# A change to a kernel

A Trainium2 kernel in Tile for eight cores. Each change is traced through the code before it is run; then its result is given, and at the end why.

## The inputs

From the reference program:

~~~python
D_MODEL = 2048
BATCH = 1
SEQ = 256
DEPTH = 1
N_MIXERS = 2
N_A = (DEPTH + N_MIXERS - 1) // N_MIXERS
N_B = DEPTH // N_MIXERS
HEAD_DIM = 64
N_MAPS = D_MODEL // HEAD_DIM
DA_HEADS = N_MAPS // 2
DA_VDIM = 2 * HEAD_DIM
SW_Q_HEADS = N_MAPS
SW_KV_HEADS = 4
SW_WINDOW = 128
BLOCK = 128
NUM_BUCKETS = 32
MAX_DISTANCE = 128
D_FF = 5632
CONV_WIDTH = 3
EPS = 1e-6
kernel_name = "hybrid_diffattn_swa_sink_convffn"
_drawn_inputs = setup_float32
def setup_float32(seed: int = 0) -> dict:
    key = jax.random.key(0)
    ks = jax.random.split(key, 23)
    def nrm(k, shape, scale):
        return jax.random.normal(k, shape, jnp.float32) * scale
    da_w = 2 * DA_HEADS * 2 * HEAD_DIM + DA_HEADS * DA_VDIM
    sw_w = (SW_Q_HEADS + 2 * SW_KV_HEADS) * HEAD_DIM
    return {
        "x": nrm(ks[0], (BATCH, SEQ, D_MODEL), 1.0),
        "rel_table": nrm(ks[1], (NUM_BUCKETS, N_MAPS), 0.5),
        "attn_norm_g": 1.0 + nrm(ks[2], (DEPTH, D_MODEL), 0.02),
        "ffn_norm_g": 1.0 + nrm(ks[3], (DEPTH, D_MODEL), 0.02),
        "da_w_qkv": nrm(ks[4], (N_A, D_MODEL, da_w), D_MODEL ** -0.5),
        "da_w_o": nrm(ks[5], (N_A, DA_HEADS * DA_VDIM, D_MODEL), (DA_HEADS * DA_VDIM) ** -0.5),
        "da_q_gain": 1.0 + nrm(ks[6], (N_A, HEAD_DIM), 0.02),
        "da_k_gain": 1.0 + nrm(ks[7], (N_A, HEAD_DIM), 0.02),
        "da_lam_q1": nrm(ks[8], (N_A, HEAD_DIM), 0.1),
        "da_lam_k1": nrm(ks[9], (N_A, HEAD_DIM), 0.1),
        "da_lam_q2": nrm(ks[10], (N_A, HEAD_DIM), 0.1),
        "da_lam_k2": nrm(ks[11], (N_A, HEAD_DIM), 0.1),
        "da_sub_gain": 1.0 + nrm(ks[12], (N_A, DA_VDIM), 0.02),
        "sw_w_qkv": nrm(ks[13], (N_B, D_MODEL, sw_w), D_MODEL ** -0.5),
        "sw_w_o": nrm(ks[14], (N_B, SW_Q_HEADS * HEAD_DIM, D_MODEL), (SW_Q_HEADS * HEAD_DIM) ** -0.5),
        "sw_q_gain": 1.0 + nrm(ks[15], (N_B, HEAD_DIM), 0.02),
        "sw_k_gain": 1.0 + nrm(ks[16], (N_B, HEAD_DIM), 0.02),
        "sw_sinks": nrm(ks[17], (N_B, SW_Q_HEADS), 1.0),
        "ffn_w_in": nrm(ks[18], (DEPTH, D_MODEL, 2 * D_FF), D_MODEL ** -0.5),
        "ffn_conv_w": nrm(ks[19], (DEPTH, CONV_WIDTH, 2 * D_FF), CONV_WIDTH ** -0.5),
        "ffn_conv_b": nrm(ks[20], (DEPTH, 2 * D_FF), 0.02),
        "ffn_w_out": nrm(ks[21], (DEPTH, D_FF, D_MODEL), D_FF ** -0.5),
    }
def setup_float32(seed=0):
    import zlib
    import numpy as np
    out = dict(_drawn_inputs(seed))
    spreads = {}
    factors = {'ffn_norm_g': 4.816,
     'da_q_gain': 3.904,
     'da_k_gain': 4.201,
     'da_lam_k1': 8.0,
     'da_lam_q2': 8.0,
     'da_sub_gain': 4.448,
     'ffn_conv_b': 4.697}
    for name, (base, spread) in spreads.items():
        noise = np.random.default_rng([zlib.crc32(name.encode()), seed]).standard_normal(out[name].shape)
        drawn = base * np.exp(spread * noise) if base else spread * noise
        out[name] = __import__('jax').numpy.asarray(drawn.astype(out[name].dtype))
    for name, factor in factors.items():
        out[name] = (out[name] * factor).astype(out[name].dtype)
    return out
def setup_inputs():
    return {k: jnp.asarray(v).astype(jnp.bfloat16) for k, v in setup_float32(0).items()}
~~~

## The kernel

This version passes the check below.

~~~python
import numpy as np
import ml_dtypes
import concourse.bass as bass
import concourse.tile as tile
from concourse import mybir
BF = mybir.dt.bfloat16
F32 = mybir.dt.float32
F16 = mybir.dt.float16
ACTF = mybir.ActivationFunctionType
ALU = mybir.AluOpType
AX = mybir.AxisListType
EPS = 1e-6
LAM_INIT = 0.2
GROUPS = [list(range(8))]
OUTSTANDING = 5
def input_shard_spec():
    ax = ("core_a", "core_b", "hbm")
    return {
        "rel_table": (None, ax),
        "ffn_norm_g": (None, ax),
        "da_w_o": (None, None, ax),
        "ffn_w_out": (None, None, ax),
    }
def _onehot_rev():
    d = 255 - np.arange(256)
    df = np.maximum(d, 1).astype(np.float32)
    large = 16 + (np.log(df / np.float32(16)) / np.float32(np.log(8.0)) * np.float32(16)).astype(np.int32)
    b = np.where(d < 16, d, np.minimum(large, 31))
    oh = np.zeros((32, 256), np.float32)
    oh[b, np.arange(256)] = 1.0
    return oh.astype(ml_dtypes.bfloat16)
def kernel(tc, ins, outs):
    nc = tc.nc
    out = outs[0]
    x = ins["x"]
    wqkv = ins["da_w_qkv"]
    w_in = ins["ffn_w_in"]
    act = nc.scalar.activation
    mm = nc.tensor.matmul
    SYNC = mybir.DependencyInfo(mybir.DependencyClass.Sync, mybir.DependencyReason.DATA)
    from contextlib import ExitStack
    with ExitStack() as es:
        sb = es.enter_context(tc.sbuf_pool(name="sb", bufs=1))
        wk2 = es.enter_context(tc.sbuf_pool(name="wk2", bufs=3))
        wp = es.enter_context(tc.sbuf_pool(name="wp", bufs=3))
        psz = es.enter_context(tc.psum_pool(name="psz", bufs=1))
        ps = es.enter_context(tc.psum_pool(name="ps", bufs=7))
        def bank(shape, dtype, name):
            return ps.tile(shape, dtype, name=name, tag="m")
        o_all = [[sb.tile([128, 8, 128], BF, name=f"o_all{t}{h}") for h in range(2)] for t in range(2)]
        h_all = [[sb.tile([128, 8, 128], BF, name=f"h_all{t}{cb}") for cb in range(2)] for t in range(2)]
        ssq_pad = [sb.tile([128, 256], BF, name=f"ssq_pad{t}") for t in range(2)]
        ssq_all = [t_[0:8, :] for t_ in ssq_pad]
        a_all = [[sb.tile([128, 8, 128], BF, name=f"a_all{j}_{t}") for t in range(2)] for j in range(5)]
        a_half = [sb.tile([128, 4, 128], BF, name=f"a_half_{t}") for t in range(2)]
        FIN = ((0, 0, 256), (1, 0, 192), (1, 192, 256))
        fin = [sb.tile([128, 8, 256], BF, name=f"fin{t}") for t in range(2)]
        landing = [fin[t][:, :, c0:c1] for t, c0, c1 in FIN]
        shared = [*o_all[0], *o_all[1], *h_all[0], *h_all[1], *ssq_all, *[b for a in a_all for b in a], *a_half]
        cc = es.enter_context(
            tc.collective(replica_groups=GROUPS, sems=len(shared) + len(FIN), shared_outs=[t[:] for t in shared] + [t[:] for t in fin])
        )
        sem_of = {id(t): s for t, s in zip(shared, cc.sems)}
        def gather_ap(s, dst, src, pattern="R p f -> S p R f", **kw):
            inc = cc.remote_dma_broadcast_einops(dst, src, remote_sem=s, repeat=pattern, **kw)
            cc.wait_inc(s, inc, acquire=[dst])
        def gather(dst, src, *args, **kw):
            gather_ap(sem_of[id(dst)], dst[:], src, *args, **kw)
        es.enter_context(tc.manual_schedule(engines={mybir.EngineType.PE, mybir.EngineType.SP, mybir.EngineType.Activation, mybir.EngineType.DVE}))
        ones = sb.tile([128, 256], BF, name="ones")
        nc.vector.memset(ones[:], 1.0)
        ident = sb.tile([128, 128], BF, name="ident")
        nc.gpsimd.memset(ident[:], 0.0)
        nc.gpsimd.affine_select(out=ident[:], in_=ident[:], compare_op=ALU.not_equal, fill=1.0, base=0, pattern=[[-1, 128]], channel_multiplier=1)
        anti = sb.tile([128, 128], BF, name="anti")
        nc.gpsimd.memset(anti[:], 0.0)
        nc.gpsimd.affine_select(out=anti[:], in_=anti[:], compare_op=ALU.not_equal, fill=1.0, base=-127, pattern=[[1, 128]], channel_multiplier=1)
        rows1 = sb.tile([32, 128], BF, name="rows1")
        nc.vector.memset(rows1[:], 0.0)
        zt = psz.tile([128, 512], F32, name="zt", tag="z")
        def warm(n, cols=256):
            for _ in range(n):
                mm(zt[:, 0:cols], lhsT=ones[:, 0:128], rhs=ones[:, 0:cols], start=True, stop=True)
        nc.scalar.dma_start(out=rows1[0:16, :], in_=ins["attn_norm_g"][0, :].rearrange("(k p) -> k p", p=128))
        stream = []
        gate = []
        def load(dst, src):
            d = nc.sync.dma_start(out=dst, in_=src)
            if len(stream) >= OUTSTANDING:
                tc.add_manual_dep(d.ins, stream[-OUTSTANDING].ins.name, SYNC, reason="pace the weight stream")
            for g in gate:
                tc.add_manual_dep(d.ins, g.ins.name, SYNC, reason="leave the DMA engines to the exchange")
            stream.append(d)
        x_sb = [sb.tile([128, 2048], BF, name=f"x{t}") for t in range(2)]
        wq_sb, wk_sb, wv_sb = [wp.tile([128, 16, 256], BF, name=n, tag="w") for n in ("wq", "wk", "wv")]
        def load_x(t, hf):
            load(x_sb[t][:, hf * 1024:(hf + 1) * 1024], x[0, t * 128:(t + 1) * 128, hf * 1024:(hf + 1) * 1024])
        load_x(0, 0)
        stream.append(nc.scalar.dma_start(out=x_sb[0][:, 1024:], in_=x[0, 0:128, 1024:]))
        rel_sb = sb.tile([32, 4], BF, name="rel_sb")
        nc.scalar.dma_start(out=rel_sb[:], in_=ins["rel_table"][:, :])
        oh_d = nc.inline_tensor(_onehot_rev(), name="onehot_rev")
        oh = sb.tile([32, 256], BF, name="oh")
        nc.scalar.dma_start(out=oh[:], in_=oh_d[:, :])
        nc.scalar.preload_act_table_set("natural_log_exp_and_others")
        pid = nc.sync.partition_id()
        def load_w(w_sb, base, cs=range(4), kn_=4):
            for c in cs:
                load(
                    w_sb[:, c * kn_:(c + 1) * kn_, :],
                    wqkv[0, c * kn_ * 128:(c + 1) * kn_ * 128, bass.ds(pid * 256 + base, 256)].rearrange("(k p) n -> p k n", p=128),
                )
        gr_d = nc.dram_tensor("gr_scratch", [4, 384], BF)
        gr_sb = sb.tile([4, 384], BF, name="gr_sb")
        btoe = sb.tile([128, 4, 256], BF, name="btoe")
        xs = sb.tile([128, 2, 256], BF, name="xs")
        winH = sb.tile([128, 16, 128], BF, name="winH")
        wo_sb = sb.tile([128, 16, 256], BF, name="wo")
        wo_v = ins["da_w_o"][0].rearrange("(k p) n -> p k n", p=128)
        winA = sb.tile([128, 16, 512], BF, name="winA")
        winB = sb.tile([128, 16, 896], BF, name="winB")
        w_in_v = w_in[0].rearrange("(k p) n -> p k n", p=128)
        wout_t = [wp.tile([128, 16, 256], BF, name=f"wout{j}", tag="w") for j in range(3)]
        wout_sb = [wout_t[j // 2][:, (j % 2) * 8:(j % 2) * 8 + 8, :] for j in range(5)]
        wouth_sb = wout_t[2][:, 8:12, :]
        w_out_v = ins["ffn_w_out"][0].rearrange("(r c) n -> c r n", c=704)
        def weights():
            for c in range(4):
                yield wo_sb[:, c * 4:(c + 1) * 4, :], wo_v[:, c * 4:(c + 1) * 4, :]
            for w_sb, off, n, width in ((winA, 0, 4, 256), (winB, 256, 2, 448)):
                for k in range(0, 16, n):
                    for g in range(2):
                        yield w_sb[:, k:k + n, g * width:(g + 1) * width], w_in_v[:, k:k + n, bass.ds(pid * 704 + g * 5632 + off, width)]
            for j in range(5):
                for q in range(2):
                    yield wout_sb[j][:, q * 4:(q + 1) * 4], w_out_v[j * 128:(j + 1) * 128, q * 4:(q + 1) * 4]
                    if j < 4:
                        r = j * 2 + q
                        yield wouth_sb[r * 16:(r + 1) * 16], ins["ffn_w_out"][0, r * 704 + 640:(r + 1) * 704].rearrange("(a p) n -> p a n", a=4)
        rest = weights()
        def load_next(n):
            for _, (dst, src) in zip(range(n), rest):
                load(dst, src)
        load_w(wq_sb, 0)
        rows1b = sb.tile([32, 128], BF, name="rows1b")
        nc.gpsimd.memset(rows1b[:], 0.0)
        for k, nm in ((0, "da_q_gain"), (1, "da_k_gain")):
            nc.gpsimd.dma_start(out=rows1b[k:k + 1, :].rearrange("o (t d) -> o t d", t=2), in_=ins[nm][0:1, :].unsqueeze(1).broadcast_to([1, 2, 64]))
        nc.gpsimd.dma_start(out=rows1b[2:3, :], in_=ins["da_sub_gain"][0:1, :])
        nc.gpsimd.dma_start(out=rows1b[3:5, :], in_=ins["ffn_norm_g"][0, :].rearrange("(k p) -> k p", p=128))
        lam_in = sb.tile([1, 4, 64], BF, name="lam_in")
        for k, nm in enumerate(("da_lam_q1", "da_lam_k1", "da_lam_q2", "da_lam_k2")):
            nc.gpsimd.dma_start(out=lam_in[:, k, :], in_=ins[nm][0:1, :])
        gpid = nc.gpsimd.partition_id()
        rows2 = sb.tile([64, 128], BF, name="rows2")
        nc.vector.memset(rows2[:], 0.0)
        cw, cb_ = ins["ffn_conv_w"], ins["ffn_conv_b"]
        for g in range(2):
            for tap in range(3):
                nc.gpsimd.dma_start(out=rows2[g * 20 + tap * 5: g * 20 + tap * 5 + 5, :], in_=cw[0, tap, bass.ds(gpid * 704 + g * 5632, 640)].rearrange("(j c) -> j c", c=128))
            nc.gpsimd.dma_start(out=rows2[g * 20 + 15:g * 20 + 20, :], in_=cb_[0, bass.ds(gpid * 704 + g * 5632, 640)].rearrange("(j c) -> j c", c=128))
            nc.gpsimd.dma_start(out=rows2[40:43, g * 64:(g + 1) * 64], in_=cw[0, :, bass.ds(gpid * 704 + g * 5632 + 640, 64)])
            nc.gpsimd.dma_start(out=rows2[43:44, g * 64:(g + 1) * 64], in_=cb_[0:1, bass.ds(gpid * 704 + g * 5632 + 640, 64)])
        bones = sb.tile([128, 128], BF, name="bones")
        nc.vector.memset(bones[:], 0.0)
        nc.vector.memset(bones[0:64, 0:64], 1.0 / 64)
        nc.vector.memset(bones[64:128, 64:128], 1.0 / 64)
        ones_s = sb.tile([128, 128], BF, name="ones_s")
        nc.vector.memset(ones_s[:], 1.0 / 2048)
        eps_t = sb.tile([128, 2], F32, name="eps_t")
        nc.vector.memset(eps_t[:, 0:1], EPS)
        nc.vector.memset(eps_t[:, 1:2], EPS * EPS)
        ones_v = sb.tile([128, 128], BF, name="ones_v")
        nc.vector.memset(ones_v[:], 1.0 / 128)
        nc.vector.memset(gr_sb[:], -1e30)
        ones_1 = sb.tile([1, 128], F32, name="ones_1")
        nc.vector.memset(ones_1[:], 1.0)
        conv_in = [sb.tile([128, 258], BF, name=f"conv_in{i}") for i in range(11)]
        for t_ in conv_in:
            nc.vector.memset(t_[:, 0:2], 0.0)
        cols1 = sb.tile([128, 32], F32, name="cols1")
        xT = [sb.tile([128, 16, 128], BF, name=f"xT{t}") for t in range(2)]
        scr = sb.tile([128, 1024], BF, name="scr")
        ssq4 = sb.tile([128, 2, 2], F32, name="ssq4")
        msx = sb.tile([128, 2], F32, name="msx")
        rx = sb.tile([128, 2], F32, name="rx")
        emx = sb.tile([128, 2, 128], BF, name="emx")
        def x_tr(t, c):
            pt = bank([128, 4, 128], BF, "pt")
            for k in range(4):
                nc.tensor.transpose(pt[:, k, :], x_sb[t][:, (c * 4 + k) * 128:(c * 4 + k + 1) * 128], ident[:])
            return pt
        def x_ev(t, c, pt, on_act):
            if on_act:
                for k in range(4):
                    act(xT[t][:, c * 4 + k, :], pt[:, k, :], ACTF.Copy, scale=cols1[:, c * 4 + k:c * 4 + k + 1])
            else:
                nc.vector.tensor_tensor(xT[t][:, c * 4:(c + 1) * 4, :], pt[:], cols1[:, c * 4:(c + 1) * 4].unsqueeze(2).broadcast_to([128, 4, 128]), ALU.mult)
        def x_squares(t, hfs=(0, 1)):
            for hf in hfs:
                act(scr[:], x_sb[t][:, hf * 1024:(hf + 1) * 1024], ACTF.Square, accum_out=ssq4[:, hf, t:t + 1])
        scr2 = sb.tile([128, 1280], BF, name="scr2")
        def x_squares_act1():
            act(scr[:, 0:768], x_sb[1][:, 0:768], ACTF.Square, accum_out=ssq4[:, 0, 1:2])
        def x_squares_dve1():
            xs_ = x_sb[1][:, 768:]
            nc.vector.tensor_tensor_reduce(scr2[:], xs_, xs_, 1.0, 0.0, ALU.mult, ALU.add, ssq4[:, 1, 1:2])
        def x_stats(t):
            c = slice(t, t + 1)
            nc.vector.tensor_scalar(msx[:, c], ssq4[:, 0, c], ssq4[:, 1, c], 1.0 / 2048, ALU.add, ALU.mult)
            nc.vector.tensor_scalar(emx[:, t, :], ones[:, 0:128], msx[:, c], EPS, ALU.mult, ALU.mult)
        def rsqrt(dst, src, eps=EPS):
            act(dst, src, ACTF.Ln, bias=eps_t[:, 0:1] if eps == EPS else eps_t[:, 1:2])
            act(dst, dst, ACTF.Exp, scale=-0.5)
        def proj(dst, w_sb, t, kts):
            for kt in kts:
                for h in range(2):
                    mm(dst[:, h, :], lhsT=w_sb[:, kt, h * 128:(h + 1) * 128], rhs=xT[t][:, kt, :], start=kt == 0 and h == 0, stop=kt == 15 and h == 1)
        pvv = [None, None]
        def proj_v(t, kts):
            for kt in kts:
                mm(pvv[t][:], lhsT=xT[t][:, kt, :], rhs=wv_sb[:, kt, :], start=kt == 0, stop=kt == 15)
        v_sb = [sb.tile([128, 256], BF, name=f"v_sb{t}") for t in range(2)]
        def v_copy(t):
            act(v_sb[t][:], pvv[t][:], ACTF.Copy, scale=rx[:, t:t + 1])
        class Norm:
            def __init__(self, acc, t, gain, nm):
                self.acc, self.t, self.gain, self.nm = acc, t, gain, nm + str(t)
            def square(self):
                self.sq = sb.tile([128, 2, 128], BF, name="sq" + self.nm)
                act(self.sq[:], self.acc[:], ACTF.Square)
            def var(self):
                self.pv = bank([128, 2, 128], F32, "pv" + self.nm)
                mm(self.pv[:], lhsT=bones[:], rhs=self.sq[:], start=True, stop=False)
                for h in range(2):
                    mm(self.pv[:, h, :], lhsT=emx[:, self.t, :], rhs=ident[:], start=False, stop=h == 1)
            def rstd(self):
                self.rs = sb.tile([128, 2, 128], F32, name="rs" + self.nm)
                rsqrt(self.rs[:], self.pv[:], EPS * EPS)
            def scale(self, rev=False):
                n_ = sb.tile([128, 2, 128], F16, name="n" + self.nm)
                nc.vector.scalar_tensor_tensor(n_[:, :, ::-1] if rev else n_[:], self.acc[:], gains[:, self.gain:self.gain + 1], self.rs[:], ALU.mult, ALU.mult)
                return n_
        qn, kn = [None, None], [None, None]
        sc = [None, None]
        def scores(b):
            sc[b] = [bank([128, 2, 128 * (b + 1)], F32, f"s{b}_{m}") for m in range(2)]
            for h in range(2):
                for kb in range(b + 1):
                    for m in range(2):
                        r = slice(m * 64, m * 64 + 64)
                        mm(sc[b][m][:, h, kb * 128:(kb + 1) * 128], lhsT=qn[b][r, h, :], rhs=kn[kb][r, h, :], start=h == 0 and kb == 0, stop=h == 1 and kb == b)
        nsc = [sb.tile([128, 4, 128 * (b + 1)], F32, name=f"nsc{b}") for b in range(2)]
        zsum = [sb.tile([128, 4], F32, name=f"zsum{b}") for b in range(2)]
        nmax = [sb.tile([128, 4], F32, name=f"nmax{b}") for b in range(2)]
        zr = [sb.tile([128, 4], F32, name=f"zr{b}") for b in range(2)]
        pe = [sb.tile([128, 4, 128 * (b + 1)], BF, name=f"pe{b}") for b in range(2)]
        dg = [sb.tile([128, 4, 128], BF, name=f"dg{b}") for b in range(2)]
        def row_max(b, hs=(0, 1)):
            for h in hs:
                for m in range(2):
                    c = m * 2 + h
                    nc.vector.tensor_tensor_reduce(nsc[b][:, c, :], sc[b][m][:, h, :], btoe[:, 2 * h + m, 128 * (1 - b):256], -1.0, 3.0e38, ALU.add, ALU.min, nmax[b][:, c:c + 1])
        def exps(b):
            for h in range(2):
                for m in range(2):
                    c = m * 2 + h
                    act(pe[b][:, c, :], nsc[b][:, c, :], ACTF.Exp, scale=-1.0, bias=nmax[b][:, c:c + 1], accum_out=zsum[b][:, c:c + 1])
        def diags(b, h):
            nc.vector.reciprocal(zr[b][:, h:4:2], zsum[b][:, h:4:2])
            if h == 0:
                nc.vector.tensor_scalar(dg[b][:, h, :], anti[:], zr[b][:, h:h + 1], None, ALU.mult)
            else:
                act(dg[b][:, h, :], anti[:], ACTF.Copy, scale=zr[b][:, h:h + 1])
            nc.vector.tensor_scalar(dg[b][:, 2 + h, :], anti[:], zr[b][:, 2 + h:3 + h], nlam[:], ALU.mult, ALU.mult)
        po = [None, None]
        aT = [sb.tile([128, 2, b + 1, 128], BF, name=f"aT{b}") for b in range(2)]
        oT = [sb.tile([128, 2, 128], BF, name=f"oT{b}") for b in range(2)]
        ors = [sb.tile([128, 2, 128], F32, name=f"ors{b}") for b in range(2)]
        osq = [sb.tile([128, 2, 128], BF, name=f"osq{b}") for b in range(2)]
        pas = [[None, None], [None, None]]
        def combine_h(b, h):
            pa = bank([128, b + 1, 128], F32, f"pa{b}{h}")
            for kb in range(b + 1):
                for m in range(2):
                    mm(pa[:, kb, :], lhsT=pe[b][:, 2 * m + h, kb * 128:(kb + 1) * 128], rhs=dg[b][:, 2 * m + h, :], start=m == 0 and kb == 0, stop=m == 1 and kb == b)
            pas[b][h] = pa
        def copy_h(b, h):
            nc.vector.tensor_copy(aT[b][:, h], pas[b][h][:])
        def attend(b):
            po[b] = bank([128, 2, 128], F32, f"po{b}")
            for h in range(2):
                for kb in range(b + 1):
                    mm(po[b][:, h, :], lhsT=v_sb[kb][:, h * 128:(h + 1) * 128], rhs=aT[b][:, h, kb, :], start=kb == 0, stop=kb == b)
            act(osq[b][:], po[b][:], ACTF.Square)
        pov_ = [None, None]
        def sub_var(b):
            pov_[b] = bank([128, 2, 128], F32, f"pov{b}")
            mm(pov_[b][:], lhsT=ones_v[:], rhs=osq[b][:], start=True, stop=True)
        def sub_norm(b):
            pov = pov_[b]
            for h in range(2):
                rsqrt(ors[b][:, h, :], pov[:, h, :])
                g = nc.vector.scalar_tensor_tensor(oT[b][:, h, :], po[b][:, h, :], gains[:, 2:3], ors[b][:, h, :], ALU.mult, ALU.mult)
                gather(o_all[b][h], oT[b][:, h, :])
            gate.append(g)
        hT = [sb.tile([128, 2, 128], BF, name=f"hT{t}") for t in range(2)]
        hsq = [sb.tile([128, 2, 128], BF, name=f"hsq{t}") for t in range(2)]
        gains = sb.tile([128, 8], F32, name="gains")
        def o_rhs(t, kt):
            return o_all[t][kt % 2][:, kt // 2, :]
        def h_rhs(t, kt):
            return h_all[t][kt % 2][:, kt // 2, :]
        def out_proj(t, mids=(), between=None):
            ph = [bank([128, 128], F32, f"ph{t}{cb}") for cb in range(2)]
            for cb in range(2):
                mm(ph[cb][:], lhsT=xs[:, t, cb * 128:(cb + 1) * 128], rhs=ident[:], start=True, stop=False)
            for i in range(2):
                for cb in range(2):
                    if i * 2 + cb in mids:
                        mids[i * 2 + cb]()
                    for r in range(8):
                        kt = 2 * r + i
                        mm(ph[cb][:], lhsT=wo_sb[:, kt, cb * 128:(cb + 1) * 128], rhs=o_rhs(t, kt), start=False, stop=i == 1 and r == 7)
            hg = sb.tile([128, 2, 128], BF, name=f"hg{t}")
            for cb in range(2):
                g_ = nc.vector.tensor_scalar(hg[:, cb, :], ph[cb][:], gains[:, 3 + cb:4 + cb], None, ALU.mult)
                gather(h_all[t][cb], hg[:, cb, :])
                if between and cb == 0:
                    between()
            gate.append(g_)
            phs[t] = ph
        phs = [None, None]
        def out_copies(t):
            ph = phs[t]
            for cb in range(2):
                act(hsq[t][:, cb, :], ph[cb][:], ACTF.Square)
            for cb in range(2):
                act(hT[t][:, cb, :], ph[cb][:], ACTF.Copy)
        def row_sums(t):
            pss = bank([128, 128], F32, f"pss{t}")
            for cb in range(2):
                mm(pss[:], lhsT=ones[:, 0:128], rhs=hsq[t][:, cb, :], start=cb == 0, stop=cb == 1)
            ssq = sb.tile([1, 256], BF, name=f"ssq{t}")
            nc.vector.tensor_copy(ssq[:, 0:128], pss[0:1, :])
            g_ = nc.vector.tensor_tensor(ssq[:, 128:256], pss[0:1, :], ssq[:, 0:128], ALU.subtract)
            gather(ssq_all[t], ssq[:], "R p f -> S (R p) f")
            gate.append(g_)
        warm(10)
        p1 = bank([128, 32], BF, "p1")
        nc.tensor.transpose(p1[:], rows1[:], ident[0:32, 0:32])
        nc.vector.tensor_copy(cols1[:], p1[:])
        pts = [x_tr(0, c) for c in range(2)]
        x_ev(0, 0, pts[0], False)
        x_ev(0, 1, pts[1], True)
        for c in range(2, 4):
            x_ev(0, c, x_tr(0, c), False)
        pr = bank([4, 256], F32, "pr")
        mm(pr[:], lhsT=rel_sb[:], rhs=oh[:], start=True, stop=True)
        nc.vector.tensor_copy(gr_sb[:, 0:256], pr[:])
        load_w(wk_sb, 2048, range(2))
        nc.sync.dma_start(out=gr_d[:, :], in_=gr_sb[:])
        load_w(wk_sb, 2048, range(2, 3))
        load_w(wk_sb, 2048, range(6, 8), 2)
        load_x(1, 0)
        load_x(1, 1)
        load_w(wv_sb, 4096, range(1))
        base_ap = gr_d[:, :]
        nc.sync.dma_start(out=btoe[:], in_=bass.AP(base_ap.tensor, 0, [[1, 128], [384, 4], [1, 256]]))
        load_w(wv_sb, 4096, range(1, 4))
        for t in range(2):
            nc.gpsimd.tensor_copy(xs[:, t, :], x_sb[t][:, bass.ds(gpid * 256, 256)])
        load_next(7)
        for t_ in ssq_pad:
            nc.vector.memset(t_[:], 0.0)
        x_squares(0)
        x_stats(0)
        pq0 = bank([128, 2, 128], F32, "pq0")
        proj(pq0, wq_sb, 0, range(16))
        p1b = bank([128, 32], BF, "p1b")
        nc.tensor.transpose(p1b[:], rows1b[:], ident[0:32, 0:32])
        nc.vector.tensor_copy(gains[:, 0:5], p1b[:, 0:5])
        nc.vector.tensor_scalar(gains[:, 0:1], gains[:, 0:1], 0.125, None, ALU.mult)
        nc.vector.tensor_scalar(gains[:, 2:3], gains[:, 2:3], 1.0 - LAM_INIT, None, ALU.mult)
        q0 = Norm(pq0, 0, 0, "q")
        q0.square()
        pk0 = bank([128, 2, 128], F32, "pk0")
        proj(pk0, wk_sb, 0, range(0, 4))
        q0.var()
        proj(pk0, wk_sb, 0, range(4, 16))
        lsum = sb.tile([1, 2], F32, name="lsum")
        lprod = sb.tile([1, 2, 64], F32, name="lprod")
        for k in range(2):
            nc.vector.tensor_tensor(lprod[:, k, :], lam_in[:, 2 * k, :], lam_in[:, 2 * k + 1, :], ALU.mult)
        nc.vector.reduce_sum(lsum[:], lprod[:], axis=AX.X)
        rsqrt(rx[:, 0:1], msx[:, 0:1])
        q0.rstd()
        qn[0] = q0.scale(True)
        act(lsum[:], lsum[:], ACTF.Exp)
        nlam = sb.tile([128, 1], F32, name="nlam")
        nlam1 = sb.tile([1, 1], F32, name="nlam1")
        nc.vector.tensor_tensor(nlam1[:], lsum[:, 1:2], lsum[:, 0:1], ALU.subtract)
        nc.vector.tensor_scalar(nlam1[:], nlam1[:], -LAM_INIT, None, ALU.add)
        plam = bank([128, 1], F32, "plam")
        mm(plam[:], lhsT=ones_1[:], rhs=nlam1[:], start=True, stop=True)
        k0 = Norm(pk0, 0, 1, "k")
        k0.square()
        pts = [x_tr(1, 0)]
        x_ev(1, 0, pts[0], False)
        k0.var()
        k0.rstd()
        pts += [x_tr(1, 1)]
        x_ev(1, 1, pts[1], False)
        pts += [x_tr(1, c) for c in range(2, 4)]
        x_ev(1, 2, pts[2], True)
        kn[0] = k0.scale()
        x_ev(1, 3, pts[3], False)
        pq1 = bank([128, 2, 128], F32, "pq1")
        proj(pq1, wq_sb, 1, range(0, 8))
        scores(0)
        row_max(0)
        exps(0)
        nc.vector.tensor_copy(nlam[:], plam[:])
        pvv[0] = bank([128, 256], F32, "pvv0")
        proj_v(0, range(8))
        proj(pq1, wq_sb, 1, range(8, 12))
        proj_v(0, range(8, 16))
        diags(0, 0)
        combine_h(0, 0)
        proj(pq1, wq_sb, 1, range(12, 14))
        diags(0, 1)
        v_copy(0)
        copy_h(0, 0)
        combine_h(0, 1)
        copy_h(0, 1)
        proj(pq1, wq_sb, 1, range(14, 16))
        pk1 = bank([128, 2, 128], F32, "pk1")
        proj(pk1, wk_sb, 1, range(0, 2))
        x_squares_act1()
        attend(0)
        x_squares_dve1()
        proj(pk1, wk_sb, 1, range(2, 7))
        q1 = Norm(pq1, 1, 0, "q")
        q1.square()
        sub_var(0)
        x_stats(1)
        proj(pk1, wk_sb, 1, range(7, 16))
        sub_norm(0)
        load_next(3)
        k1 = Norm(pk1, 1, 1, "k")
        k1.square()
        q1.var()
        pvv[1] = bank([128, 256], F32, "pvv1")
        proj_v(1, range(0, 2))
        k1.var()
        q1.rstd()
        k1.rstd()
        rsqrt(rx[:, 1:2], msx[:, 1:2])
        proj_v(1, range(2, 8))
        qn[1] = q1.scale(True)
        kn[1] = k1.scale()
        out_proj(0, {3: lambda: scores(1)}, lambda: row_max(1, (0,)))
        load_next(7)
        row_max(1, (1,))
        exps(1)
        proj_v(1, range(8, 16))
        diags(1, 0)
        diags(1, 1)
        v_copy(1)
        out_copies(0)
        cols2 = sb.tile([128, 64], F32, name="cols2")
        def conv_params():
            p2 = bank([128, 64], BF, "p2")
            nc.tensor.transpose(p2[:], rows2[:], ident[0:64, 0:64])
            nc.vector.tensor_copy(cols2[:], p2[:])
        def mix_1(h):
            combine_h(1, h)
            copy_h(1, h)
        def norm_1():
            sub_var(1)
            sub_norm(1)
            load_next(3)
        rB = sb.tile([128, 256], F32, name="rB")
        todo = []
        prev = [None, None]
        def flush():
            for b in todo:
                b.s1()
                if prev[0]:
                    prev[0].s2().silu()
                if prev[1]:
                    prev[1].s3()
                prev[0], prev[1] = b, prev[0]
            todo.clear()
        def row_stats(t):
            prs = bank([128, 128], F32, f"prs{t}")
            for p in range(2):
                mm(prs[:], lhsT=ones_s[:], rhs=ssq_pad[t][:, p * 128:(p + 1) * 128], start=p == 0, stop=p == 1)
            rsqrt(rB[:, t * 128:(t + 1) * 128], prs[:])
        def up(regions, t, kts, after=()):
            for kt in kts:
                if kt in after:
                    after[kt]()
                for dst, w_sb, col, first, last in regions:
                    mm(dst, lhsT=w_sb[:, kt, col:col + 128], rhs=h_rhs(t, kt), start=first and kt == 0, stop=last and kt == 15)
        COLS = [(winA, 0), (winA, 256), (winA, 128), (winA, 384), (winB, 0), (winB, 448), (winB, 128), (winB, 576), (winB, 256), (winB, 704), (winH, 0)]
        def regions(pu, blocks):
            return [(pu[:, i, :], *COLS[b], i == 0, i == len(blocks) - 1) for i, b in enumerate(blocks)]
        def tap(blk, k):
            if blk == 10:
                return cols2[:, 40 + k:41 + k]
            c = blk % 2 * 20 + k * 5 + blk // 2
            return cols2[:, c:c + 1]
        class Block:
            def __init__(self, j, t, pus):
                self.j, self.t, self.pus = j, t, pus
                self.blks = (10,) if j == 5 else (2 * j, 2 * j + 1)
                self.c = [sb.tile([128, 128], BF, name=f"c{j}_{t}_{i}") for i in range(len(pus))]
                self.lo = 2 + t * 128
            def s1(self):
                lo, t = self.lo, self.t
                for pu, blk, c1 in zip(self.pus, self.blks, self.c):
                    tt = conv_in[blk]
                    nc.vector.tensor_tensor(tt[:, lo:lo + 128], pu, rB[:, t * 128:(t + 1) * 128], ALU.mult)
                    act(c1[:], tt[:, lo:lo + 128], ACTF.Identity, scale=tap(blk, 2), bias=tap(blk, 3))
                return self
            def s2(self):
                for k in (1, 0):
                    for c1, blk in zip(self.c, self.blks):
                        nc.vector.scalar_tensor_tensor(c1[:], conv_in[blk][:, self.lo - 2 + k:self.lo + 126 + k], tap(blk, k), c1[:], ALU.mult, ALU.add)
                return self
            def silu(self):
                n = 64 if self.j == 5 else 128
                if self.j == 5:
                    self.up = wk2.tile([64, 128], BF, name="uph")
                    act(self.up[:], self.c[0][64:128, :], ACTF.Copy)
                else:
                    self.up = self.c[1]
                self.sg = wk2.tile([n, 128], BF, name="sg")
                act(self.sg[:], self.c[0][0:n, :], ACTF.Silu)
                return self
            def s3(self):
                j, t = self.j, self.t
                aj = sb.tile([64 if j == 5 else 128, 128], BF, name=f"aj{j}_{t}")
                nc.vector.tensor_tensor(aj[:], self.sg[:], self.up[:], ALU.mult)
                if j == 5:
                    gather(a_half[t], aj[:], "R (a p) f -> S (R p) a f", sizes={"a": 4})
                else:
                    gather(a_all[j][t], aj[:])
        def ffn_in(t, j, tag):
            n = sum(1 if k == 5 else 2 for k in j)
            pu = bank([128, n, 128], F32, f"pu{tag}{t}")
            blks = [b for k in j for b in ((10,) if k == 5 else (2 * k, 2 * k + 1))]
            it = iter(range(n))
            return regions(pu, blks), [Block(k, t, [pu[:, next(it), :] for _ in range(1 if k == 5 else 2)]) for k in j]
        def out_1():
            out_proj(1)
            load_next(100)
        r, bs = ffn_in(0, (0, 1), "A")
        up(r, 0, (0, 2, 4, 6, 1, 3, 5, *range(7, 16)), {1: lambda: mix_1(0), 3: lambda: mix_1(1), 8: lambda: attend(1), 10: norm_1})
        r0, b0 = ffn_in(0, (2, 3), "B")
        r1, b1 = ffn_in(1, (2, 3), "B")
        up(r0, 0, range(0, 4), {2: lambda: row_sums(0)})
        out_proj(1)
        out_copies(1)
        up(r0, 0, range(4, 8), {4: lambda: row_stats(0), 6: conv_params})
        load_next(2)
        r, bs1 = ffn_in(1, (0, 1), "A")
        up(r, 1, (0, 2))
        row_sums(1)
        load_next(100)
        for b in bs:
            b.s1()
        for b in bs:
            b.s2()
        up(r, 1, (4, 6, 8, 1, 3, 5, 7, *range(9, 16)), {13: lambda: row_stats(1)})
        up(r0, 0, range(8, 12))
        nc.scalar.preload_act_table(ACTF.Silu)
        for b in bs:
            b.silu().s3()
        todo += bs1
        flush()
        for g in range(2):
            nc.vector.tensor_copy(winH[:, :, g * 64:(g + 1) * 64], winB[:, :, g * 448 + 384:g * 448 + 448])
        up(r1, 1, range(0, 6))
        up(r0, 0, range(12, 16))
        up(r1, 1, range(6, 16))
        todo += b0
        todo += b1[:1]
        for t in range(2):
            for j, tag in ((4, "C"), (5, "H")):
                r, bs = ffn_in(t, (j,), tag)
                up(r, t, range(16))
                todo += bs
            if t == 0:
                todo += b1[1:]
        flush()
        prev[0].s2().silu()
        prev[1].s3()
        prev[0].s3()
        for i, (t, c0, c1) in enumerate(FIN):
            pout = bank([128, c1 - c0], F32, f"pout{i}")
            for cb in range(2):
                lo, hi = max(c0, cb * 128), min(c1, cb * 128 + 128)
                if lo < hi:
                    mm(pout[:, lo - c0:hi - c0], lhsT=hT[t][:, cb, :], rhs=ident[:, lo - cb * 128:hi - cb * 128], start=lo == c0, stop=False)
            for j in range(5):
                for r in range(8):
                    mm(pout[:], lhsT=a_all[j][t][:, r, :], rhs=wout_sb[j][:, r, c0:c1], start=False, stop=False)
            for a in range(4):
                mm(pout[:], lhsT=a_half[t][:, a, :], rhs=wouth_sb[:, a, c0:c1], start=False, stop=a == 3)
            ob = sb.tile([128, c1 - c0], BF, name=f"ob{i}")
            act(ob[:], pout[:], ACTF.Copy)
            gather_ap(cc.sems[len(shared) + i], landing[i], ob[:])
            if i != 1:
                nc.sync.dma_start(out=out[0, t * 128:(t + 1) * 128, :].rearrange("p (r n) -> p r n", r=8), in_=fin[t][:])
~~~

## The check

Each version is built for the chip and then run in the instruction-level simulator with its race detector on. The run must end, and the outputs must be finite and agree with the reference within bounds. A version can fail by a data race, a semaphore race, a deadlock, NaN or inf, wrong values, a read of memory that it has not written, or a refusal by the build. The simulator fills memory that was never written with NaN and refuses most reads of bytes that still belong to an earlier tile. Tile gives a tile its slot at its first write; tiles of one tag take their slots in the order in which the code first writes them, while other ready work may be reordered; a deadlock over slots is found when the kernel is built.

## Change 1, to the kernel above

~~~diff
--- before.py
+++ after.py
@@ -130,7 +130,9 @@
             for w_sb, off, n, width in ((winA, 0, 4, 256), (winB, 256, 2, 448)):
                 for k in range(0, 16, n):
                     for g in range(2):
-                        yield w_sb[:, k:k + n, g * width:(g + 1) * width], w_in_v[:, k:k + n, bass.ds(pid * 704 + g * 5632 + off, width)]
+                        m = n // 2 if (n, k, g) in ((4, 4, 0), (4, 8, 1)) else n
+                        for q in range(k, k + n, m):
+                            yield w_sb[:, q:q + m, g * width:(g + 1) * width], w_in_v[:, q:q + m, bass.ds(pid * 704 + g * 5632 + off, width)]
             for j in range(5):
                 for q in range(2):
                     yield wout_sb[j][:, q * 4:(q + 1) * 4], w_out_v[j * 128:(j + 1) * 128, q * 4:(q + 1) * 4]
@@ -446,7 +448,7 @@
         x_stats(1)
         proj(pk1, wk_sb, 1, range(7, 16))
         sub_norm(0)
-        load_next(3)
+        load_next(4)
         k1 = Norm(pk1, 1, 1, "k")
         k1.square()
         q1.var()
@@ -560,10 +562,10 @@
         up(r, 0, (0, 2, 4, 6, 1, 3, 5, *range(7, 16)), {1: lambda: mix_1(0), 3: lambda: mix_1(1), 8: lambda: attend(1), 10: norm_1})
         r0, b0 = ffn_in(0, (2, 3), "B")
         r1, b1 = ffn_in(1, (2, 3), "B")
-        up(r0, 0, range(0, 4), {2: lambda: row_sums(0)})
+        up(r0, 0, range(0, 4), {1: lambda: row_sums(0), 2: conv_params})
         out_proj(1)
         out_copies(1)
-        up(r0, 0, range(4, 8), {4: lambda: row_stats(0), 6: conv_params})
+        up(r0, 0, range(4, 8), {4: lambda: row_stats(0)})
         load_next(2)
         r, bs1 = ffn_in(1, (0, 1), "A")
         up(r, 1, (0, 2))
~~~

### Trace

1. The hunks in order.
 - `weights()`: the winA pieces with (n,k,g) = (4,4,0) and (4,8,1) are yielded as two DMAs of two k-rows each. winB has n = 2, so it matches neither tuple.
 - After `sub_norm(0)`: `load_next(3)` becomes `load_next(4)`.
 - `row_sums(0)` moves from kt 2 to kt 1 of the first `up(r0, ...)`, and `conv_params` moves from kt 6 of the second call to kt 2 of the first. This touches banks of tag "m", `rows2`, `cols2`, `hsq[0]` and `ssq0`.

2. Split shapes. For k=4, m = 2 and q runs 4, 6, writing `w_sb[:, 4:6, 0:256]` and `[:, 6:8, 0:256]`. For k=8, g=1, q runs 8, 10 over columns 256:512. The source slices use the same q and the same column offset. The union equals the old piece, so coverage closes.

3. Counts of the generator. `zip(range(n), rest)` draws from `range` first, so a finished call takes no extra piece from `rest`.
 - Old: wo 4, winA 8, so winB begins at piece 13.
 - New: wo 4, winA 10, so winB begins at piece 15.
 - Old running totals at the calls 7, 3, 7, 3 (`norm_1`), 2: 7, 10, 17, 20, 22.
 - New totals at 7, 4, 7, 3, 2: 7, 11, 18, 21, 23.
 Two pieces were added and only one extra is drawn, so from the second call of 7 onward the stream stands one old piece behind. Does any reader depend on that piece?

4. winA readers. The first `up(r, 0, ...)` of tag A uses blocks 0 to 3, all winA, with every kt. It follows `load_next(7)` after `out_proj(0)`, where 18 pieces have been issued and 14 finish winA. This closes.

5. winB pieces, in order (k,g): (0,0),(0,1),(2,0),(2,1),(4,0),(4,1),(6,0),(6,1),(8,0)...
 - After 18 pieces, four winB pieces: k 0 to 3, both halves. `up(r0, 0, range(0, 4), ...)` reads kt 0 to 3 and is covered.
 - `norm_1` is the `10:` entry of the A call and runs before r0. It raises the total to 21, or seven winB pieces; the last is (6,0).
 - Old total 20 minus 12 gave eight pieces, ending with (6,1).

6. The next reader is `up(r0, 0, range(4, 8), {4: lambda: row_stats(0)})`. `ffn_in(0, (2, 3), "B")` gives blocks 4, 5, 6, 7, and `COLS` maps these to (winB,0), (winB,448), (winB,128), (winB,576). At kt 4 and 5 both halves are written. At kt=6 the second region reads `winB[:, 6, 448:576]`, which belongs to (6,1), columns 448:896. Is it issued anywhere earlier? The remaining calls are `load_next(2)`, printed after this `up`, and `load_next(100)`. `out_1` holds another `load_next(100)` but is never called. `norm_1` runs once. No earlier writer exists.

7. Could the tracker put the DMA first? The matmuls of kt 6 and 7 are traced before the write, so the relation recorded is write after read: the DMA must wait for the matmul. PE is also in `manual_schedule`, in program order. The bytes of `winB` are in pool "sb" with bufs=1 and its own name, and this range has no other writer. The read therefore meets memory never written, on every schedule. With the simulator's NaN fill, the affected regions of `pu` (blocks 5 and 7, t=0) would also turn NaN if the read itself were let through.

8. Later readers of winB. `up(r0, 0, range(8, 12))`, the `winH` copies and `up(r1, ...)` follow `load_next(100)`, so they are covered. Only kt 6 and 7 of r0 are hit.

9. `row_sums(0)` at kt 1: it reads `hsq[0]`, written by `out_copies(0)` earlier in the text. Its gather goes out a little earlier and its `gate.append` still lies between the same load calls (`norm_1` and `load_next(2)`). This closes.

10. `conv_params` at kt 2: the transpose reads `rows2`, zeroed by memset and filled by GpSimd DMAs issued far earlier. `cols2` is allocated just above the function. Its first reader is `tap` in `b.s1()`, after `load_next(100)`, so the write comes first. Bank p2 is released by one DVE copy to `cols2`. That copy now precedes `out_proj(1)`'s DVE work and depends only on the transpose, so no slot cycle appears.

11. Weighing: the moved helpers and the split shapes hold. The piece count does not. Piece (6,1) of winB is issued after the matmuls of kt 6 and 7 that need it, which is certain and not a matter of timing. The forecast is a read of unwritten SBUF in `up(r0, 0, range(4, 8))`; NaN in the outputs would be its consequence if the read itself were let through.

Verdict before the run: it reads memory that it has not written, or goes out of bounds (chance of passing: 3 in 100).

### Result

The version read memory that it had not written, or went out of bounds.

~~~text
concourse.bass_interp.WorkerFailure: Worker process crashed during simulation: 1 (exit code 1), 2 (exit code 1), 4 (exit code 1), 5 (exit code 1), 6 (exit code 1), 7 (exit code 1)
Worker 1 raised RuntimeError: Attempt to read data for sbuf tensor winB_174 (id: 47) accessed memory that's uninitialized
(The other workers' errors are in this exception's `raised`, and on stderr.)
~~~

## Trying a fix

Step 6 names this read: worker 1's uninitialized tensor `winB_174` (id 47) is `winB`, whose (6,1) piece is not drawn before kt 6. Raising the `load_next(7)` behind `out_proj(0, ...)` to 8 supplies the missing draw where step 3's lag reaches winB, keeping both splits and helper moves.

~~~diff
--- before.py
+++ after.py
@@ -463,5 +463,5 @@
         kn[1] = k1.scale()
         out_proj(0, {3: lambda: scores(1)}, lambda: row_max(1, (0,)))
-        load_next(7)
+        load_next(8)
         row_max(1, (1,))
         exps(1)
~~~

Totals become 7, 11, 19, 22, 24. Fourteen pieces finish winA, so 22 gives eight winB pieces through (6,1), all traced before `up(r0, 0, range(4, 8), ...)`. The remaining pieces still come at `load_next(100)`. The extra load uses the existing pacing and gates and adds no tile. The residual risk is a fault hidden behind the crash, in the earlier `row_sums(0)` or `conv_params`; their inputs and banks trace cleanly. Chance of passing: 94 in 100.

The patched version passed the check.

The run confirms that one more draw removes the failure and, in the simulator, that nothing behind it fails; the patched version was not run on a chip. The patch cures the fault: the piece is issued before its reader. Both splits and the moved `row_sums(0)` and `conv_params` stay, so no part of the change is given up. By the code, `load_next(4)` in `norm_1` would also reach 22; that was not run.

## Why change 1 failed

The rule comes from the code, and the message agrees with it: a load traced after a read cannot supply it. Traced in that order, the later write only waits for the read.

Before the change, `winB` began at piece 13 and 20 pieces were drawn before `r0`, so eight `winB` pieces covered rows 0 to 7 in both halves. That count alone protected kt 4 to 7.

A chip would be harmed (not run): the matmuls of blocks 5 and 7 at kt 6 and 7 would multiply whatever SBUF held instead of the weights.

The trace in hindsight. Step 6 decided it, resting on the counts of steps 3 and 5, and these hold when recounted. The message confirms `winB` and an uninitialized read, but not the exact row or columns. The moves of `row_sums(0)` and `conv_params`, closed in steps 9 and 10, stand unchanged in the patched version, which supports those closings in the simulator only. No second fault showed.

To carry over. When a change splits pieces of a generator that is drained by fixed counts, recompute the running total at every draw and compare it with the last row and column half that each reader between draws needs.
